# A change to a kernel

A Trainium2 kernel in Tile for eight cores. Each change is traced through the code before it is run; then its result is given, and at the end why.

## The inputs

From the reference program:

~~~python
D_MODEL = 1024
BATCH = 1
SEQ = 256
DEPTH = 2
N_MIXERS = 2
CONV_WIDTH = D_MODEL
CONV_K = 3
N_HEADS = 16
HEAD_DIM = D_MODEL // N_HEADS
ATTN_WIDTH = N_HEADS * HEAD_DIM
MOBA_BLOCK = 256
MOBA_TOPK = 3
Q_CHUNK = 64
N_CONV_LAYERS = (DEPTH + 1) // 2
N_ATTN_LAYERS = DEPTH // 2
EPS = 1e-6
NEG = -1e30
kernel_name = "hybrid_shortconv_moba_gated"
_drawn_inputs = setup_float32
def setup_float32(seed: int = 0) -> dict:
    key = jax.random.key(0)
    ks = jax.random.split(key, 10)
    f32 = jnp.float32
    x = jax.random.normal(ks[0], (BATCH, SEQ, D_MODEL), f32)
    norm_g = 1.0 + 0.02 * jax.random.normal(ks[1], (DEPTH, D_MODEL), f32)
    conv_w_in = jax.random.normal(ks[2], (N_CONV_LAYERS, D_MODEL, 4 * CONV_WIDTH), f32) * D_MODEL ** -0.5
    conv_w = jax.random.normal(ks[3], (N_CONV_LAYERS, CONV_K, CONV_WIDTH), f32) * CONV_K ** -0.5
    conv_w_out = jax.random.normal(ks[4], (N_CONV_LAYERS, CONV_WIDTH, D_MODEL), f32) * CONV_WIDTH ** -0.5
    attn_w_in = jax.random.normal(ks[5], (N_ATTN_LAYERS, D_MODEL, 4 * ATTN_WIDTH), f32) * D_MODEL ** -0.5
    q_norm_g = 1.0 + 0.02 * jax.random.normal(ks[6], (N_ATTN_LAYERS, HEAD_DIM), f32)
    k_norm_g = 1.0 + 0.02 * jax.random.normal(ks[7], (N_ATTN_LAYERS, HEAD_DIM), f32)
    attn_w_out = jax.random.normal(ks[8], (N_ATTN_LAYERS, ATTN_WIDTH, D_MODEL), f32) * ATTN_WIDTH ** -0.5
    return {"x": x, "norm_g": norm_g, "conv_w_in": conv_w_in, "conv_w": conv_w,
            "conv_w_out": conv_w_out, "attn_w_in": attn_w_in, "q_norm_g": q_norm_g,
            "k_norm_g": k_norm_g, "attn_w_out": attn_w_out}
def setup_float32(seed=0):
    import zlib
    import numpy as np
    out = dict(_drawn_inputs(seed))
    spreads = {}
    factors = {'q_norm_g': 8.0, 'k_norm_g': 8.0}
    for name, (base, spread) in spreads.items():
        noise = np.random.default_rng([zlib.crc32(name.encode()), seed]).standard_normal(out[name].shape)
        drawn = base * np.exp(spread * noise) if base else spread * noise
        out[name] = __import__('jax').numpy.asarray(drawn.astype(out[name].dtype))
    for name, factor in factors.items():
        out[name] = (out[name] * factor).astype(out[name].dtype)
    return out
def setup_inputs():
    return {k: jnp.asarray(v).astype(jnp.bfloat16) for k, v in setup_float32(0).items()}
~~~

## The kernel

This version passes the check below. Lines that stand in the diff are not repeated here, as marked.

~~~python
# ... lines 1 to 3 stand in the diff
BF = mybir.dt.bfloat16
F16 = mybir.dt.float16
# ... lines 6 to 263 stand in the diff
                for k in range(8):
                    nc.tensor.matmul(pf[:], lhsT=o_all[t][:, k], rhs=wao[:, k], start=(k == 0), stop=(k == 7))
                nc.vector.tensor_tensor(out=fo[:], in0=pf[:], in1=ht[t][:], op=OP.add)
                gather(fin[t], fo[:])
                nc.sync.dma_start(out=out[T[t], :], in_=fin[t][:].rearrange("p r c -> p (r c)"))
~~~

## The check

Each version is built for the chip and then run in the instruction-level simulator with its race detector on. The run must end, and the outputs must be finite and agree with the reference within bounds. A version can fail by a data race, a semaphore race, a deadlock, NaN or inf, wrong values, a read of memory that it has not written, or a refusal by the build. The simulator fills memory that was never written with NaN and refuses most reads of bytes that still belong to an earlier tile. Tile gives a tile its slot at its first write; tiles of one tag take their slots in the order in which the code first writes them, while other ready work may be reordered; a deadlock over slots is found when the kernel is built.

## Change 1, to the kernel above

~~~diff
--- before.py
+++ after.py
@@ -1,3 +1,4 @@
+import ml_dtypes
 import numpy as np
 import concourse.bass as bass
 from concourse import mybir
@@ -6,258 +7,370 @@
 F32 = mybir.dt.float32
 AF = mybir.ActivationFunctionType
 OP = mybir.AluOpType
+AX = mybir.AxisListType.X
 SYNC = mybir.DependencyInfo(mybir.DependencyClass.Sync, mybir.DependencyReason.DATA)
 EPS = 1e-6
 NEG = -1e30
 GROUPS = [list(range(8))]
 COLS = ("core_a", "core_b", "hbm")
+CK = 1536
 def input_shard_spec():
     return {
         "conv_w": (None, None, COLS),
         "conv_w_out": (None, None, COLS),
         "attn_w_out": (None, None, COLS),
     }
+def _split3(a):
+    a = np.asarray(a, np.float64)
+    parts = []
+    for _ in range(3):
+        p = a.astype(ml_dtypes.bfloat16)
+        parts.append(p.astype(np.float64))
+        a = a - parts[-1]
+    return np.stack(parts)
+def _alibi_rows():
+    slopes = 2.0 ** (-8.0 * np.arange(1, 17) / 16)
+    out = np.zeros((8, 6, CK))
+    pos = np.arange(256)
+    for r in range(8):
+        c = out[r]
+        c[0:3, 0:256], c[3:6, 0:256] = pos, 1.0
+        c[0:3, 768:1024], c[3:6, 768:1024] = 1.0, pos
+        for h in range(2):
+            s = float(np.float32(slopes[2 * r + h]))
+            for t in range(2):
+                o = 256 + t * 256 + h * 128
+                c[0:3, o:o + 128] = _split3(np.full(128, s))
+                c[3:6, o:o + 128] = _split3(-s * pos[t * 128:t * 128 + 128])
+            o = 1024 + h * 256
+            c[0:3, o:o + 256] = _split3(s * pos)
+            c[3:6, o:o + 256] = _split3(np.full(256, -s))
+    return out.reshape(48, CK).astype(ml_dtypes.bfloat16)
 def kernel(tc, ins, outs):
     nc = tc.nc
     x, out = ins["x"][0], outs[0][0]
-    slopes_np = 2.0 ** (-8.0 * np.arange(1, 17) / 16)
-    slopes_d = nc.inline_tensor(slopes_np.astype(np.float32).reshape(8, 2), name="alibi_slopes")
+    alibi_d = nc.inline_tensor(_alibi_rows(), name="alibi_rows")
     T = [slice(0, 128), slice(128, 256)]
     with (
         tc.sbuf_pool(name="const", bufs=1) as cp,
         tc.sbuf_pool(name="work", bufs=1) as wp,
-        tc.psum_pool(name="ps", bufs=8) as pp,
+        tc.psum_pool(name="pw", bufs=1) as pw,
+        tc.psum_pool(name="ps", bufs=7) as pp,
     ):
         def ps(shape, dtype=F32, name="ps"):
             return pp.tile(shape, dtype, name=name, tag="ps")
-        nc.scalar.preload_act_table_set("natural_log_exp_and_others")
         xt = [wp.tile([128, 1024], BF, name=f"xt{i}") for i in range(2)]
         xo = wp.tile([128, 2, 128], BF, name="xo")
         wc = [wp.tile([128, 8, 128], BF, name=f"wc{j}") for j in range(4)]
-        wa = [wp.tile([128, 8, 128], BF, name=f"wa{j}") for j in range(4)]
+        wqk = [wp.tile([128, 8, 128], BF, name=f"wqk{j}") for j in range(2)]
+        wvz = wp.tile([128, 8, 2, 128], BF, name="wvz")
         wco = wp.tile([128, 8, 128], BF, name="wco")
         wao = wp.tile([128, 8, 128], BF, name="wao")
-        slo = cp.tile([128, 2], F32, name="slo")
-        stage = cp.tile([24, 128], BF, name="stage")
-        for tb in range(2):
-            nc.scalar.dma_start(out=xt[tb][:], in_=x[T[tb], :])
-        pid = nc.sync.partition_id()
-        w_in = ins["conv_w_in"][0].rearrange("(k p) (j n) -> p k j n", p=128, j=4)
-        a_in = ins["attn_w_in"][0].rearrange("(k p) (j n) -> p k j n", p=128, j=4)
-        def load_w(dst, src, j, h):
-            return nc.sync.dma_start(out=dst[j][:, 4 * h:4 * h + 4],
-                                     in_=src[:, 4 * h:4 * h + 4, j, bass.ds(pid * 128, 128)])
-        for j in (1, 2):
-            for h in range(2):
-                load_w(wc, w_in, j, h)
-        nc.sync.dma_start(out=slo[:], in_=slopes_d[bass.ds(pid, 1), :].broadcast_to([128, 2]))
-        for j in (3, 0):
-            for h in range(2):
-                load_w(wc, w_in, j, h)
-        nc.sync.dma_start(out=xo[:], in_=x.rearrange("(b p) c -> p b c", p=128)[:, :, bass.ds(pid * 128, 128)])
-        nc.sync.dma_start(out=wco[:], in_=ins["conv_w_out"][0].rearrange("(k p) c -> p k c", p=128))
-        wa_dma = {}
-        for j in (0, 1):
-            for h in range(2):
-                wa_dma[j, h] = load_w(wa, a_in, j, h)
-        for j in (2, 3):
-            for h in range(2):
-                wa_dma[j, h] = load_w(wa, a_in, j, h)
-        nc.sync.dma_start(out=wao[:], in_=ins["attn_w_out"][0].rearrange("(k p) c -> p k c", p=128))
-        nc.gpsimd.dma_start(out=stage[0:16, :], in_=ins["norm_g"].rearrange("l (k c) -> (l k) c", c=128))
-        nc.gpsimd.dma_start(out=stage[16:19, :], in_=ins["conv_w"][0])
-        for i, n in enumerate(("q_norm_g", "k_norm_g")):
-            for h in range(2):
-                nc.gpsimd.dma_start(out=stage[19 + i:20 + i, 64 * h:64 * h + 64], in_=ins[n][:, :])
-        ident = cp.tile([128, 128], BF, name="ident")
-        nc.gpsimd.memset(ident[:], 0.0)
-        nc.gpsimd.affine_select(out=ident[:], in_=ident[:], compare_op=OP.not_equal, fill=1.0,
-                                base=0, pattern=[[-1, 128]], channel_multiplier=1)
-        ident16 = cp.tile([128, 128], F16, name="ident16")
-        nc.vector.tensor_copy(out=ident16[:], in_=ident[:])
-        identf = cp.tile([128, 128], F32, name="identf")
-        nc.vector.tensor_copy(out=identf[:], in_=ident[:])
-        ones_f = cp.tile([128, 128], F32, name="ones_f")
-        nc.vector.memset(ones_f[:], 1.0)
-        ones_h = cp.tile([128, 128], BF, name="ones_h")
-        nc.vector.memset(ones_h[:], 0.0)
-        nc.vector.memset(ones_h[0:64, 0:64], 1.0 / 64)
-        nc.vector.memset(ones_h[64:128, 64:128], 1.0 / 64)
-        eps_t = cp.tile([128, 1], F32, name="eps_t")
-        nc.vector.memset(eps_t[:], EPS)
-        up = wp.tile([128, 258], F32, name="up")
-        nc.vector.memset(up[:, 0:2], 0.0)
-        dist = cp.tile([128, 2, 256], F32, name="dist")
-        nc.gpsimd.iota(dist[:], pattern=[[-128, 2], [1, 256]], base=0, channel_multiplier=-1,
-                       allow_small_or_imprecise_dtypes=True)
-        bias = [cp.tile([128, 2, 256], F32, name=f"bias{h}") for h in range(2)]
-        for h in range(2):
-            nc.vector.tensor_scalar(out=bias[h][:], in0=dist[:], scalar1=slo[:, h:h + 1], scalar2=None, op0=OP.mult)
-            nc.gpsimd.affine_select(out=bias[h][:], in_=bias[h][:], compare_op=OP.is_ge, fill=NEG,
-                                    base=0, pattern=[[128, 2], [-1, 256]], channel_multiplier=1)
-        pst = ps([128, 24], BF, name="pst")
-        nc.tensor.transpose(pst[:, 0:21], stage[0:21, :], ident[0:21, 0:21])
-        cst = cp.tile([128, 24], F32, name="cst")
-        nc.vector.tensor_copy(out=cst[:, 0:21], in_=pst[:, 0:21])
-        gqk = cp.tile([128, 1], F32, name="gqk")
-        nc.vector.tensor_scalar(out=gqk[:], in0=cst[:, 19:20], scalar1=cst[:, 20:21], scalar2=0.125, op0=OP.mult, op1=OP.mult)
+        ck = cp.tile([6, CK], BF, name="ck")
+        gst = cp.tile([16, 128], BF, name="gst")
+        cst_in = cp.tile([5, 128], BF, name="cst_in")
         y_all = [wp.tile([128, 8, 128], BF, name=f"y_all{t}") for t in range(2)]
         h_all = [wp.tile([128, 8, 128], BF, name=f"h_all{t}") for t in range(2)]
         o_all = [wp.tile([128, 8, 128], BF, name=f"o_all{t}") for t in range(2)]
         fin = [wp.tile([128, 8, 128], BF, name=f"fin{t}") for t in range(2)]
         ss_all = wp.tile([128, 8, 2], F32, name="ss_all")
-        with tc.collective(replica_groups=GROUPS, sems=9,
-                           shared_outs=[t[:] for t in y_all + h_all + o_all + fin] + [ss_all[:]]) as cc:
+        nc.scalar.preload_act_table_set("natural_log_exp_and_others")
+        with (
+            tc.collective(replica_groups=GROUPS, sems=9,
+                          shared_outs=[t[:] for t in y_all + h_all + o_all + fin] + [ss_all[:]]) as cc,
+            tc.manual_schedule(),
+        ):
             sem_i = iter(cc.sems)
-            def gather(dst, src, pat="R p f -> S p R f"):
+            def gather(dst, src, pat="R p f -> S p R f", **sizes):
                 s = next(sem_i)
-                inc = cc.remote_dma_broadcast_einops(dst[:], src, remote_sem=s, repeat=pat)
+                inc = cc.remote_dma_broadcast_einops(dst[:], src, remote_sem=s, repeat=pat, **({"sizes": sizes} if sizes else {}))
                 return cc.wait_inc(s, inc, acquire=[dst[:]])
+            SPREAD = "R (q k) f -> S (R q) k f"
+            for tb in range(2):
+                nc.scalar.dma_start(out=xt[tb][:], in_=x[T[tb], :])
+            nc.scalar.dma_start(out=gst[:], in_=ins["norm_g"].rearrange("l (k c) -> (l k) c", c=128))
+            pid = nc.sync.partition_id()
+            pid_p = nc.gpsimd.partition_id()
+            w_in = ins["conv_w_in"][0].rearrange("(k p) (j n) -> p k j n", p=128, j=4)
+            a_in = ins["attn_w_in"][0].rearrange("(k p) (j n) -> p k j n", p=128, j=4)
+            KH = [slice(0, 4), slice(4, 8)]
+            for j in (1, 2, 3, 0):
+                for h in KH:
+                    nc.sync.dma_start(out=wc[j][:, h], in_=w_in[:, h, j, bass.ds(pid * 128, 128)])
+            g1bf = cp.tile([128, 1], BF, name="g1bf")
+            nc.sync.dma_start(out=g1bf[:], in_=ins["norm_g"][1, bass.ds(pid * 128, 128)].rearrange("(p o) -> p o", o=1))
+            nc.sync.dma_start(out=wco[:], in_=ins["conv_w_out"][0].rearrange("(p k) c -> p k c", k=8))
+            nc.sync.dma_start(out=ck[:], in_=alibi_d[bass.ds(pid * 6, 6), :])
+            late = []
+            for j in (0, 1):
+                for h in KH:
+                    late.append(nc.sync.dma_start(out=wqk[j][:, h], in_=a_in[:, h, j, bass.ds(pid * 128, 128)]))
+            ident = cp.tile([128, 128], BF, name="ident")
+            nident = cp.tile([128, 128], BF, name="nident")
+            ident16 = cp.tile([128, 128], F16, name="ident16")
+            wz = cp.tile([128, 512], BF, name="wz")
+            nc.vector.memset(wz[:], 0.0)
+            for tile_, val in ((ident, 1.0), (nident, -1.0)):
+                nc.gpsimd.memset(tile_[:], 0.0)
+                nc.gpsimd.affine_select(out=tile_[:], in_=tile_[:], compare_op=OP.not_equal, fill=val,
+                                        base=0, pattern=[[-1, 128]], channel_multiplier=1)
+                if val > 0:
+                    nc.gpsimd.dma_start(out=cst_in[0:3, :], in_=ins["conv_w"][0])
+                    for i, n in enumerate(("q_norm_g", "k_norm_g")):
+                        nc.gpsimd.dma_start(out=cst_in[3 + i:4 + i, :].rearrange("o (h c) -> o h c", h=2),
+                                            in_=ins[n][:, :].unsqueeze(1).broadcast_to([1, 2, 64]))
+            mask_s = cp.tile([128, 128], BF, name="mask_s")
+            mask_t = cp.tile([128, 128], BF, name="mask_t")
+            for m, c in ((mask_s, 1), (mask_t, -1)):
+                nc.gpsimd.memset(m[:], 0.0)
+                nc.gpsimd.affine_select(out=m[:], in_=m[:], compare_op=OP.is_ge, fill=NEG,
+                                        base=0, pattern=[[-c, 128]], channel_multiplier=c)
+            for t in range(2):
+                nc.gpsimd.tensor_copy(out=xo[:, t], in_=xt[t][:, bass.ds(pid_p * 128, 128)])
+            ones_h = cp.tile([128, 128], BF, name="ones_h")
+            nc.vector.memset(ones_h[:], 0.0)
+            nc.vector.memset(ones_h[0:64, 0:64], 1.0 / 64)
+            nc.vector.memset(ones_h[64:128, 64:128], 1.0 / 64)
+            ones_c = cp.tile([128, 1], F32, name="ones_c")
+            nc.vector.memset(ones_c[:], 1.0)
+            eps_t = cp.tile([128, 1], F32, name="eps_t")
+            nc.vector.memset(eps_t[:], EPS)
+            up = wp.tile([128, 258], F32, name="up")
+            nc.vector.memset(up[:, 0:2], 0.0)
+            v = [wp.tile([128, 2, 65], BF, name=f"v{t}") for t in range(2)]
+            for t in range(2):
+                nc.vector.memset(v[t][:, :, 64:65], 1.0)
+            nc.vector.tensor_copy(out=ident16[:], in_=ident[:])
+            warm = pw.tile([128, 512], F32, name="warm")
+            def warm_up(n, cols=512):
+                for _ in range(n):
+                    nc.tensor.matmul(warm[:, 0:cols], lhsT=wz[:, 0:128], rhs=wz[:, 0:cols], start=True, stop=True)
+            warm_up(8)
+            ssh = wp.tile([128, 2, 2], F32, name="ssh")
             ssq = wp.tile([128, 2], F32, name="ssq")
-            junk = wp.tile([128, 1024], BF, name="junk")
+            junk = wp.tile([128, 2, 512], BF, name="junk")
             rs0 = wp.tile([128, 2], F32, name="rs0")
             lnx = wp.tile([128, 2], F32, name="lnx")
             xs = [wp.tile([128, 1024], F16, name=f"xs{i}") for i in range(2)]
-            xT = [wp.tile([128, 8, 128], F16, name=f"xT{i}") for i in range(2)]
-            for tb in range(2):
+            xT = wp.tile([128, 8, 256], F16, name="xT")
+            def half_ssq(tb):
+                nc.scalar.activation(out=junk[:, 0], in_=xt[tb][:, 0:512], func=AF.Square, accum_out=ssh[:, tb, 0:1])
+                nc.vector.tensor_tensor_reduce(out=junk[:, 1], in0=xt[tb][:, 512:1024], in1=xt[tb][:, 512:1024], scale=1.0,
+                                               scalar=0.0, op0=OP.mult, op1=OP.add, accum_out=ssh[:, tb, 1:2])
+            def inv_rms(tb):
                 c = slice(tb, tb + 1)
-                nc.scalar.activation(out=junk[:], in_=xt[tb][:], func=AF.Square, accum_out=ssq[:, c])
+                nc.vector.tensor_tensor(out=ssq[:, c], in0=ssh[:, tb, 0:1], in1=ssh[:, tb, 1:2], op=OP.add)
                 nc.scalar.activation(out=lnx[:, c], in_=ssq[:, c], func=AF.Ln, scale=1.0 / 1024, bias=eps_t[:])
                 nc.scalar.activation(out=rs0[:, c], in_=lnx[:, c], func=AF.Exp, scale=-0.5)
-                nc.vector.tensor_scalar(out=xs[tb][:], in0=xt[tb][:], scalar1=rs0[:, c], scalar2=None, op0=OP.mult)
-                pt = ps([128, 8, 128], F16, name=f"pt{tb}")
-                for k in range(8):
-                    nc.tensor.transpose(pt[:, k], xs[tb][:, k * 128:(k + 1) * 128], ident16[:])
-                nc.vector.tensor_tensor(out=xT[tb][:, 0:5], in0=pt[:, 0:5],
-                                        in1=cst[:, 0:5].unsqueeze(2).broadcast_to([128, 5, 128]), op=OP.mult)
-                for k in range(5, 8):
-                    nc.scalar.activation(out=xT[tb][:, k], in_=pt[:, k], func=AF.Copy, scale=cst[:, k:k + 1])
-            pj = [ps([128, 256], name=f"pj{j}") for j in range(4)]
-            for j in (1, 2, 3, 0):
-                for tb in range(2):
-                    for k in range(8):
-                        nc.tensor.matmul(pj[j][:, T[tb]], lhsT=wc[j][:, k], rhs=xT[tb][:, k],
-                                         start=(tb == 0 and k == 0), stop=(k == 7), skip_group_check=True)
-            pb, pc, pv, pz = pj
+            def scale_x(tb):
+                for h in range(2):
+                    hs = slice(512 * h, 512 * h + 512)
+                    nc.vector.tensor_scalar(out=xs[tb][:, hs], in0=xt[tb][:, hs], scalar1=rs0[:, tb:tb + 1], scalar2=None, op0=OP.mult)
+            half_ssq(0)
+            inv_rms(0)
+            half_ssq(1)
+            pst = ps([128, 24], BF, name="pst")
+            g2x = cp.tile([128, 8, 2], BF, name="g2x")
+            gf = cp.tile([128, 8], F32, name="gf")
+            nc.tensor.transpose(pst[:, 0:16], gst[:], ident[0:16, 0:16])
+            scale_x(0)
+            nc.vector.tensor_copy(out=g2x[:], in_=pst[:, 0:8].unsqueeze(2).broadcast_to([128, 8, 2]))
+            nc.vector.tensor_copy(out=gf[:], in_=pst[:, 0:8])
+            inv_rms(1)
+            pt = [ps([128, 8, 128], F16, name=f"pt{tb}") for tb in range(2)]
+            def transpose_x(tb):
+                for k in range(8):
+                    nc.tensor.transpose(pt[tb][:, k], xs[tb][:, k * 128:(k + 1) * 128], ident16[:])
+            def evac_x(tb):
+                nv = 6
+                for a, b in ((0, 4), (4, nv)):
+                    nc.vector.tensor_tensor(
+                        out=xT[:, a:b, T[tb]].rearrange("p k (a b) -> p k a b", b=2),
+                        in0=pt[tb][:, a:b].rearrange("p k (a b) -> p k a b", b=2),
+                        in1=g2x[:, a:b].unsqueeze(2).broadcast_to([128, b - a, 64, 2]), op=OP.mult)
+                for k in range(nv, 8):
+                    nc.scalar.activation(out=xT[:, k, T[tb]], in_=pt[tb][:, k], func=AF.Copy, scale=gf[:, k:k + 1])
+            warm_up(2)
+            transpose_x(0)
+            scale_x(1)
+            evac_x(0)
+            warm_up(1)
+            transpose_x(1)
+            evac_x(1)
+            psc = pst[:, 16:24]
+            nc.tensor.transpose(psc[:, 0:5], cst_in[:], ident[0:5, 0:5])
+            cst = cp.tile([128, 5], F32, name="cst")
+            nc.vector.tensor_copy(out=cst[:], in_=psc[:, 0:5])
+            gqk = cp.tile([128, 1], F32, name="gqk")
+            nc.vector.tensor_scalar(out=gqk[:], in0=cst[:, 3:4], scalar1=cst[:, 4:5], scalar2=0.125, op0=OP.mult, op1=OP.mult)
+            g1own = cp.tile([128, 1], F32, name="g1own")
+            pc, pv, pz, pb = [ps([128, 256], name=f"pj{j}") for j in (1, 2, 3, 0)]
+            def proj(p, j, ks, cols, first, last):
+                for k in ks:
+                    nc.tensor.matmul(p[:, cols], lhsT=wc[j][:, k], rhs=xT[:, k, cols], start=first and k == ks[0],
+                                     stop=last and k == ks[-1], skip_group_check=True)
+            K8 = list(range(8))
+            ALL = slice(0, 256)
+            proj(pc, 1, K8, T[0], True, True)
+            proj(pv, 2, K8, T[0], True, True)
+            proj(pc, 1, K8, T[1], False, True)
+            proj(pv, 2, K8, T[1], False, True)
+            proj(pz, 3, K8, ALL, True, True)
+            proj(pb, 0, K8[:4], T[0], True, False)
+            proj(pb, 0, K8[:4], T[1], False, False)
+            proj(pb, 0, K8[4:], T[0], False, True)
+            proj(pb, 0, K8[4:], T[1], False, True)
             cs = wp.tile([128, 256], F32, name="cs")
             zs = wp.tile([128, 256], F32, name="zs")
             a0 = wp.tile([128, 256], F32, name="a0")
-            nc.scalar.copy(out=cs[:], in_=pc[:])
-            nc.vector.tensor_tensor(out=up[:, 2:258], in0=cs[:], in1=pv[:], op=OP.mult)
-            nc.vector.tensor_scalar(out=a0[:], in0=up[:, 0:256], scalar1=cst[:, 16:17], scalar2=None, op0=OP.mult)
-            nc.vector.scalar_tensor_tensor(out=a0[:], in0=up[:, 1:257], scalar=cst[:, 17:18], in1=a0[:], op0=OP.mult, op1=OP.add)
-            nc.vector.scalar_tensor_tensor(out=a0[:], in0=up[:, 2:258], scalar=cst[:, 18:19], in1=a0[:], op0=OP.mult, op1=OP.add)
-            def silu_gate(e, z, zin):
-                nc.vector.tensor_scalar(out=e, in0=zin, scalar1=-44.0, scalar2=None, op0=OP.max)
+            def sigmoid(e):
                 nc.scalar.activation(out=e, in_=e, func=AF.Exp, scale=-1.0)
                 nc.scalar.activation(out=e, in_=e, func=AF.Ln, bias=1.0)
                 nc.scalar.activation(out=e, in_=e, func=AF.Exp, scale=-1.0)
-            silu_gate(zs[:], None, pz[:])
-            nc.vector.tensor_tensor(out=zs[:], in0=zs[:], in1=pz[:], op=OP.mult)
+            nc.scalar.copy(out=cs[:], in_=pc[:])
+            nc.vector.tensor_tensor(out=up[:, 2:258], in0=cs[:], in1=pv[:], op=OP.mult)
+            nc.vector.tensor_scalar(out=a0[:], in0=up[:, 0:256], scalar1=cst[:, 0:1], scalar2=None, op0=OP.mult)
+            nc.vector.scalar_tensor_tensor(out=a0[:], in0=up[:, 1:257], scalar=cst[:, 1:2], in1=a0[:], op0=OP.mult, op1=OP.add)
+            nc.vector.tensor_scalar(out=zs[:], in0=pz[:], scalar1=-44.0, scalar2=None, op0=OP.max)
+            nc.vector.scalar_tensor_tensor(out=a0[:], in0=up[:, 2:258], scalar=cst[:, 2:3], in1=a0[:], op0=OP.mult, op1=OP.add)
+            nc.vector.tensor_tensor(out=a0[:], in0=a0[:], in1=pz[:], op=OP.mult)
+            sigmoid(zs[:])
             nc.vector.tensor_tensor(out=a0[:], in0=a0[:], in1=zs[:], op=OP.mult)
             y = [wp.tile([128, 128], BF, name=f"y{t}") for t in range(2)]
-            for t in range(2):
-                nc.vector.tensor_tensor(out=y[t][:], in0=a0[:, T[t]], in1=pb[:, T[t]], op=OP.mult)
-                gather(y_all[t], y[t][:])
+            y_op = []
+            for t in range(2):
+                y_op.append(nc.vector.tensor_tensor(out=y[t][:], in0=a0[:, T[t]], in1=pb[:, T[t]], op=OP.mult))
+                gather(y_all[t], y[t][:], SPREAD, k=8)
+            nc.vector.tensor_copy(out=g1own[:], in_=g1bf[:])
             hT = [wp.tile([128, 128], BF, name=f"hT{t}") for t in range(2)]
             ht = [wp.tile([128, 128], F32, name=f"ht{t}") for t in range(2)]
+            sq1 = [wp.tile([128, 128], F32, name=f"sq1{t}") for t in range(2)]
             ssp = wp.tile([128, 2], F32, name="ssp")
-            sqj = wp.tile([128, 128], F32, name="sqj")
-            g1own = cp.tile([128, 1], F32, name="g1own")
-            g1bf = cp.tile([128, 1], BF, name="g1bf")
-            nc.sync.dma_start(out=g1bf[:], in_=ins["norm_g"][1, bass.ds(pid * 128, 128)].rearrange("(p o) -> p o", o=1))
-            nc.vector.tensor_copy(out=g1own[:], in_=g1bf[:])
-            for t in range(2):
-                ph = ps([128, 128], name=f"ph{t}")
-                nc.tensor.matmul(ph[:], lhsT=xo[:, t], rhs=ident[:], start=True, stop=False)
-                for k in range(8):
-                    nc.tensor.matmul(ph[:], lhsT=wco[:, k], rhs=y_all[t][:, k], start=False, stop=(k == 7))
-                nc.vector.tensor_scalar(out=hT[t][:], in0=ph[:], scalar1=g1own[:], scalar2=None, op0=OP.mult)
+            ph = [ps([128, 128], name=f"ph{t}") for t in range(2)]
+            pht = [ps([128, 128], name=f"pht{t}") for t in range(2)]
+            pss = ps([128, 2], name="pss")
+            for t in range(2):
+                nc.tensor.matmul(ph[t][:], lhsT=xo[:, t], rhs=ident[:], start=True, stop=False)
+                nc.tensor.matmul(pht[t][:], lhsT=ident[:], rhs=xo[:, t], start=True, stop=False)
+            sst0 = ps([128, 2, 2, 128], name="sst0")
+            s1 = ps([128, 2, 256], name="s1")
+            def mm(o, l, r, start=False, stop=False):
+                return nc.tensor.matmul(o, lhsT=l, rhs=r, start=start, stop=stop, skip_group_check=True)
+            two = [128, 2, 128]
+            rhs_t = ck[:, 256:768].rearrange("p (t h q) -> p t h q", t=2, h=2)
+            rhs_s = ck[:, 1024:1536].rearrange("p (h k) -> p h k", h=2)
+            mm(sst0[:, 0], ck[:, 768:896], rhs_s[:, :, 0:128], start=True)
+            mm(sst0[:, 0], ident[:], mask_s[:].unsqueeze(1).broadcast_to(two))
+            mm(sst0[:, 1], ck[:, 0:128], rhs_t[:, 0])
+            mm(sst0[:, 1], ident[:], mask_t[:].unsqueeze(1).broadcast_to(two))
+            mm(s1[:], ck[:, 896:1024], rhs_s, start=True)
+            mm(s1[:, :, 128:256], ident[:], mask_s[:].unsqueeze(1).broadcast_to(two))
+            warm_up(5)
+            for t in range(2):
+                for k in range(8):
+                    nc.tensor.matmul(ph[t][:], lhsT=wco[:, k], rhs=y_all[t][:, k], start=False, stop=(k == 7))
+                nc.vector.tensor_scalar(out=hT[t][:], in0=ph[t][:], scalar1=g1own[:], scalar2=None, op0=OP.mult)
                 gather(h_all[t], hT[t][:])
-            for t in range(2):
-                pht = ps([128, 128], name=f"pht{t}")
-                nc.tensor.matmul(pht[:], lhsT=ident[:], rhs=xo[:, t], start=True, stop=False)
-                for k in range(8):
-                    nc.tensor.matmul(pht[:], lhsT=y_all[t][:, k], rhs=wco[:, k], start=False, stop=(k == 7))
-                nc.scalar.activation(out=sqj[:], in_=pht[:], func=AF.Square, accum_out=ssp[:, t:t + 1])
-                nc.vector.tensor_copy(out=ht[t][:], in_=pht[:])
+                nc.scalar.activation(out=sq1[t][:], in_=ph[t][:], func=AF.Square)
+            for t in range(2):
+                mm(pss[:, t:t + 1], sq1[t][:], ones_c[:], start=(t == 0), stop=True)
+            nc.vector.tensor_copy(out=ssp[:], in_=pss[:])
             gather(ss_all, ssp[:])
+            for t in range(2):
+                for k in range(8):
+                    nc.tensor.matmul(pht[t][:], lhsT=y_all[t][:, k], rhs=wco[:, k], start=False, stop=(k == 7))
+                nc.vector.tensor_copy(out=ht[t][:], in_=pht[t][:])
+            st1 = ps([128, 2, 2, 128], name="st1")
+            mm(st1[:, :, 0], ck[:, 0:128], rhs_t[:, 1], start=True)
+            mm(st1[:, :, 1], ck[:, 128:256], rhs_t[:, 1])
+            mm(st1[:, :, 1], ident[:], mask_t[:].unsqueeze(1).broadcast_to(two))
+            warm_up(3)
+            for j in (2, 3):
+                for h in KH:
+                    late.append(nc.sync.dma_start(out=wvz[:, h, j - 2], in_=a_in[:, h, j, bass.ds(pid * 128, 128)]))
+            late.append(nc.sync.dma_start(out=wao[:], in_=ins["attn_w_out"][0].rearrange("(p k) c -> p k c", k=8)))
+            qk = [ps([128, 4, 128], name=f"qk{t}") for t in range(2)]
+            pvz = ps([128, 2, 2, 128], name="pvz")
+            for t in range(2):
+                for j in range(2):
+                    for k in range(8):
+                        mm(qk[t][:, j], wqk[j][:, k], h_all[t][:, k], start=(j == 0 and k == 0), stop=(k == 7))
             msc = wp.tile([128, 2], F32, name="msc")
-            nc.vector.tensor_reduce(out=msc[:], in_=ss_all[:].rearrange("p r t -> p t r"), axis=mybir.AxisListType.X, op=OP.add)
+            mse = wp.tile([128, 2], BF, name="mse")
+            scol = wp.tile([128, 2], F32, name="scol")
+            nc.vector.tensor_reduce(out=msc[:], in_=ss_all[:].rearrange("p r t -> p t r"), axis=AX, op=OP.add)
             nc.vector.tensor_scalar(out=msc[:], in0=msc[:], scalar1=1.0 / 1024, scalar2=EPS, op0=OP.mult, op1=OP.add)
-            scol = wp.tile([128, 2], F32, name="scol")
+            nc.vector.tensor_scalar(out=mse[:], in0=msc[:], scalar1=EPS, scalar2=None, op0=OP.mult)
             nc.scalar.activation(out=scol[:], in_=msc[:], func=AF.Ln)
             nc.scalar.activation(out=scol[:], in_=scol[:], func=AF.Exp, scale=-0.5)
-            dms = wp.tile([128, 2, 128], F32, name="dms")
-            pms = ps([128, 256], name="pms")
-            for t in range(2):
-                nc.vector.tensor_scalar(out=dms[:, t], in0=identf[:], scalar1=msc[:, t:t + 1], scalar2=None, op0=OP.mult)
-                nc.tensor.matmul(pms[:, T[t]], lhsT=ones_f[:], rhs=dms[:, t], start=(t == 0), stop=True, skip_group_check=True)
-            ms = wp.tile([128, 256], F32, name="ms")
-            nc.vector.tensor_copy(out=ms[:], in_=pms[:])
-            srow = wp.tile([128, 256], F32, name="srow")
-            nc.scalar.activation(out=srow[:], in_=ms[:], func=AF.Ln)
-            nc.scalar.activation(out=srow[:], in_=srow[:], func=AF.Exp, scale=-0.5)
-            qkn = [wp.tile([128, 2, 128], F16, name=f"qkn{t}") for t in range(2)]
-            v = [wp.tile([128, 128], BF, name=f"v{t}") for t in range(2)]
-            g2 = [wp.tile([128, 128], F32, name=f"g2{t}") for t in range(2)]
+            s2 = [wp.tile([128, 2, 128], BF, name=f"s2{t}") for t in range(2)]
+            r = [wp.tile([128, 2, 128], F32, name=f"r{t}") for t in range(2)]
+            qn = [wp.tile([128, 128], F16, name=f"qn{t}") for t in range(2)]
+            kn = wp.tile([128, 256], F16, name="kn")
+            for t in range(2):
+                nc.scalar.activation(out=s2[t][:], in_=qk[t][:, 0:2], func=AF.Square)
+                mm(qk[t][:, 2:4], mse[:, t:t + 1].broadcast_to([128, 128]), ident[:].unsqueeze(1).broadcast_to(two))
+                mm(qk[t][:, 2:4], ones_h[:], s2[t][:], stop=True)
+            for t in range(2):
+                nc.scalar.activation(out=r[t][:], in_=qk[t][:, 2:4], func=AF.Ln)
+                nc.scalar.activation(out=r[t][:], in_=r[t][:], func=AF.Exp, scale=-0.5)
+                nc.vector.scalar_tensor_tensor(out=qn[t][:], in0=qk[t][:, 0], scalar=gqk[:], in1=r[t][:, 0], op0=OP.mult, op1=OP.mult)
+                nc.vector.tensor_tensor(out=kn[:, T[t]], in0=qk[t][:, 1], in1=r[t][:, 1], op=OP.mult)
+            for t in range(2):
+                for k in range(8):
+                    mm(pvz[:, t], h_all[t][:, k], wvz[:, k], start=(t == 0 and k == 0), stop=(k == 7))
+            z2 = wp.tile([128, 2, 128], F32, name="z2")
+            g2 = wp.tile([128, 2, 128], F32, name="g2")
+            HS = [slice(0, 64), slice(64, 128)]
+            def heads(a):
+                return a.rearrange("p (h d) -> p h d", h=2)
+            def vz(t):
+                s = scol[:, t:t + 1]
+                nc.vector.tensor_scalar(out=v[t][:, :, 0:64], in0=heads(pvz[:, t, 0]), scalar1=s, scalar2=None, op0=OP.mult)
+                nc.vector.tensor_scalar(out=z2[:, t], in0=pvz[:, t, 1], scalar1=s, scalar2=-44.0, op0=OP.mult, op1=OP.max)
+            mx = [[wp.tile([128, 1], BF, name=f"mx{t}{h}") for h in range(2)] for t in range(2)]
+            S = [[sst0[:, 0, h] for h in range(2)], [s1[:, h] for h in range(2)]]
+            ST = [[sst0[:, 1, h:h + 1] for h in range(2)], [st1[:, h] for h in range(2)]]
+            pT = [[wp.tile([128, t + 1, 128], BF, name=f"pT{t}{h}") for h in range(2)] for t in range(2)]
+            rinv = [[wp.tile([128, 1], F32, name=f"rinv{t}{h}") for h in range(2)] for t in range(2)]
             y2 = [wp.tile([128, 128], BF, name=f"y2{t}") for t in range(2)]
-            for t in range(2):
-                pqk = ps([128, 2, 128], name=f"pqk{t}")
-                for j in range(2):
-                    for k in range(8):
-                        nc.tensor.matmul(pqk[:, j], lhsT=wa[j][:, k], rhs=h_all[t][:, k],
-                                         start=(j == 0 and k == 0), stop=(k == 7), skip_group_check=True)
-                s2 = wp.tile([128, 2, 128], BF, name=f"s2{t}")
-                nc.scalar.activation(out=s2[:], in_=pqk[:], func=AF.Square)
-                pr = ps([128, 2, 128], name=f"pr{t}")
-                nc.tensor.matmul(pr[:], lhsT=ones_h[:], rhs=s2[:], start=True, stop=True)
-                r = wp.tile([128, 2, 128], F32, name=f"r{t}")
-                nc.vector.scalar_tensor_tensor(out=r[:], in0=ms[:, T[t]].unsqueeze(1).broadcast_to([128, 2, 128]), scalar=EPS,
-                                               in1=pr[:], op0=OP.mult, op1=OP.add)
-                nc.scalar.activation(out=r[:], in_=r[:], func=AF.Ln)
-                nc.scalar.activation(out=r[:], in_=r[:], func=AF.Exp, scale=-0.5)
-                nc.vector.scalar_tensor_tensor(out=qkn[t][:, 0], in0=pqk[:, 0], scalar=gqk[:], in1=r[:, 0], op0=OP.mult, op1=OP.mult)
-                nc.vector.tensor_tensor(out=qkn[t][:, 1], in0=pqk[:, 1], in1=r[:, 1], op=OP.mult)
-                pvv = ps([128, 128], name=f"pvv{t}")
-                for k in range(8):
-                    nc.tensor.matmul(pvv[:], lhsT=h_all[t][:, k], rhs=wa[2][:, k], start=(k == 0), stop=(k == 7))
-                nc.vector.tensor_scalar(out=v[t][:], in0=pvv[:], scalar1=scol[:, t:t + 1], scalar2=None, op0=OP.mult)
-                pzz = ps([128, 128], name=f"pzz{t}")
-                for k in range(8):
-                    nc.tensor.matmul(pzz[:], lhsT=wa[3][:, k], rhs=h_all[t][:, k], start=(k == 0), stop=(k == 7))
-                z2 = wp.tile([128, 128], F32, name=f"z2{t}")
-                nc.vector.tensor_tensor(out=z2[:], in0=pzz[:], in1=srow[:, T[t]], op=OP.mult)
-                silu_gate(g2[t][:], None, z2[:])
-                nc.vector.tensor_tensor(out=g2[t][:], in0=g2[t][:], in1=z2[:], op=OP.mult)
-            for t in range(2):
-                nk = t + 1
-                po = ps([128, 128], name=f"po{t}")
+            y2T = [wp.tile([128, 128], BF, name=f"y2T{t}") for t in range(2)]
+            def scores(t):
                 for h in range(2):
-                    hs = slice(64 * h, 64 * h + 64)
-                    n = 128 * nk
-                    sc = ps([128, 256], name=f"sc{h}{t}")
-                    for kb in range(nk):
-                        nc.tensor.matmul(sc[:, T[kb]], lhsT=qkn[t][hs, 0], rhs=qkn[kb][hs, 1], start=(kb == 0), stop=True, skip_group_check=True)
-                    S = wp.tile([128, 256], F32, name=f"S{h}{t}")
-                    mx = wp.tile([128, 1], F32, name=f"mx{h}{t}")
-                    rsum = wp.tile([128, 1], F32, name=f"rsum{h}{t}")
-                    pe = wp.tile([128, 256], BF, name=f"pe{h}{t}")
-                    dg = wp.tile([128, 128], BF, name=f"dg{h}{t}")
-                    nc.vector.tensor_tensor_reduce(out=S[:, 0:n], in0=sc[:, 0:n], in1=bias[h][:, t, 0:n], scale=-1.0,
-                                                   scalar=3e38, op0=OP.add, op1=OP.min, accum_out=mx[:])
-                    nc.scalar.activation(out=pe[:, 0:n], in_=S[:, 0:n], func=AF.Exp, scale=-1.0, bias=mx[:], accum_out=rsum[:])
-                    nc.vector.reciprocal(out=rsum[:], in_=rsum[:])
-                    nc.vector.tensor_scalar(out=dg[:], in0=ident[:], scalar1=rsum[:], scalar2=None, op0=OP.mult)
-                    pT = ps([128, 2, 128], name=f"pT{h}{t}")
-                    for kb in range(nk):
-                        nc.tensor.matmul(pT[:, kb], lhsT=pe[:, T[kb]], rhs=dg[:], start=(kb == 0), stop=True, skip_group_check=True)
-                    pTs = wp.tile([128, 2, 128], BF, name=f"pTs{h}{t}")
-                    nc.vector.tensor_copy(out=pTs[:, 0:nk], in_=pT[:, 0:nk])
-                    for kb in range(nk):
-                        nc.tensor.matmul(po[hs, :], lhsT=v[kb][:, hs], rhs=pTs[:, kb], start=(kb == 0), stop=(kb == nk - 1), skip_group_check=True)
-                    nc.vector.tensor_tensor(out=y2[t][hs, :], in0=po[hs, :], in1=g2[t][hs, :], op=OP.mult)
-                gather(o_all[t], y2[t][:])
+                    mm(S[t][h], qn[t][HS[h]], kn[HS[h], 0:128 * (t + 1)], stop=True)
+                    for kb in range(t + 1):
+                        mm(ST[t][h][:, kb], kn[HS[h], T[kb]], qn[t][HS[h]])
+            def softmax(t):
+                for h in range(2):
+                    nc.vector.tensor_reduce(out=mx[t][h][:], in_=S[t][h], axis=AX, op=OP.max)
+                    mm(ST[t][h], mx[t][h][:].broadcast_to([128, 128]),
+                       nident[:].unsqueeze(1).broadcast_to([128, t + 1, 128]), stop=True)
+                    nc.scalar.activation(out=pT[t][h][:], in_=ST[t][h], func=AF.Exp)
+            def attend(t, po, yT):
+                for h in range(2):
+                    for kb in range(t + 1):
+                        mm(po[:, h], pT[t][h][:, kb], v[kb][:, h], start=(kb == 0), stop=(kb == t))
+                    nc.vector.reciprocal(out=rinv[t][h][:], in_=po[:, h, 64:65])
+                    nc.vector.scalar_tensor_tensor(out=y2[t][:, HS[h]], in0=po[:, h, 0:64], scalar=rinv[t][h][:],
+                                                   in1=g2[:, t, HS[h]], op0=OP.mult, op1=OP.mult)
+                nc.tensor.transpose(yT[:], y2[t][:], ident[:])
+                nc.vector.tensor_copy(out=y2T[t][:], in_=yT[:])
+                gather(o_all[t], y2T[t][:], SPREAD, k=8)
+            po0 = ps([128, 2, 65], name="po0")
+            scores(0)
+            scores(1)
+            softmax(0)
+            vz(0)
+            vz(1)
+            softmax(1)
+            sigmoid(z2[:])
+            for t in range(2):
+                nc.vector.scalar_tensor_tensor(out=g2[:, t], in0=pvz[:, t, 1], scalar=scol[:, t:t + 1], in1=z2[:, t], op0=OP.mult, op1=OP.mult)
+            yT0 = ps([128, 128], BF, name="yT0")
+            attend(0, po0, yT0)
+            po1 = ps([128, 2, 65], name="po1")
+            yT1 = ps([128, 128], BF, name="yT1")
+            attend(1, po1, yT1)
             for t in range(2):
                 pf = ps([128, 128], name=f"pf{t}")
                 fo = wp.tile([128, 128], BF, name=f"fo{t}")
~~~

### Trace

1. Hunks in order.
- Header: `ml_dtypes`, `AX`, `CK`, and `_alibi_rows` building a [48,1536] bf16 table.
- Pools: `pw` takes 1 bank and `ps` takes 7 slots of one tag.
- Loads: `ck`, `gst` and `cst_in` replace `slo` and `stage`; `wco` and `wao` become "(p k) c"; `wvz` is loaded late; `xo` becomes a GpSimd copy.
- Scheduling: everything after the opening of the collective sits under `tc.manual_schedule()`.
- Layer 1: split square sums, paired-column `evac_x`, reordered `proj`, `SPREAD` gathers, square sums by matmul.
- Layer 2: bias and mask are preloaded into `sst0`, `s1` and `st1`; scores are accumulated in both orientations; v gains a ones column; output is token-major, then transposed.

2. PSUM space and slots. `warm` [128,512] F32 is one bank, and 1 + 7 = 8. First writes run pst, pt0, pt1, pc, pv, pz, pb (7 held), then ph0, pht0, ph1, pht1, sst0, s1, pss, st1, qk0, qk1, pvz, po0, yT0, po1, yT1, pf0, pf1. ph0, pht0 and ph1 together need pst, pt0 and pt1; pst's last reader is the `cst` copy. pht1 needs the `cs` copy of pc, s1 needs `a0*pz`, and pss needs the y[1] product with pb. None of these depends on a later TensorE instruction. st1 follows both reads of ph0 (`hT`, `sq1`). At pvz the live set is sst0, s1, st1, qk0, qk1, pvz; po0 makes seven. yT0 needs qk0 or qk1, last read for `qn`/`kn`, before `scores`. No slot cycle appears.

3. Semaphores. `sems=9`; the gathers are y 2, h 2, ss 1, o 2, fin 2, which makes 9. Each takes its own semaphore.

4. Does `SPREAD` match the weights? Local channel q*8+k of rank R lands at partition R*16+q, index k. Global channel R*128+q*8+k equals (R*16+q)*8+k, the row that "(p k) c" puts at p,k. The source walk q then k is plain partition order, so it can collapse to one partition step. How the helper emits it is not printed.

5. Layer 1 values. g2x and gf hold rows 0 to 7 of `gst`, the layer-0 gains. `cst` columns 0:3 are conv taps and columns 3 and 4 the q and k gains; the old indices 16 to 20 became 0 to 4 everywhere. The transpose of 5 bf16 columns zeroes the half-word at column 21, inside the 24-wide pst and unused. `proj(pc, 1, K8, T[1], False, True)` has no start, but the T[0] start cleared the whole bank's bits, so its first write overwrites. pb's T[0] and T[1] halves follow the same rule, as the Trainium skill's PSUM page describes.

6. Square sums. `sq1` is [channel, token]; against `ones_c` it gives [token,1]. pss column 1 carries no start and finds clear bits. ss_all is per token, summed over ranks, as `scol` wants. `half_ssq` writes ssh halves 0 and 1 before `inv_rms` adds them.

7. Norm of q and k. In `qk[t]`, columns 0:2 hold q and k; columns 2:4 first receive EPS*msc by the ident matmul, then the head mean from `ones_h`. That is m + eps*ms, the old `r` expression. ACT reads columns 0:2 of the same bank before TensorE writes 2:4; Tile orders two engines on a bank.

8. Bias. At S: rows 0:3 give 1·s·k and rows 3:6 give pos·(−s), so s(k−q). At ST: k·s − s·q, equal. `mask_s` keeps p ≥ j; `mask_t` keeps j ≥ p. Positions up to 255 are exact in bf16, and s is split in three. The bf16 `mx` is subtracted from numerator and denominator alike, since column 64 of v sums the same pT; its rounding cancels. NEG yields exp = 0.

9. Score accumulation, by hand. `scores(0)`, h=0: `mm(S[t][h], qn[t][HS[h]], kn[HS[h], 0:128 * (t + 1)], stop=True)` uses partitions 0:64 and writes sst0[:,0,0]; the ST matmul writes sst0[:,1,0], also from 0:64. h=1: operands at 64:128 write sst0[:,0,1] and sst0[:,1,1]. `sst0` is 2*2*128*4 = 2048 bytes, one bank. So four adjacent matmuls go to one bank on all four quadrants, two from row tile 0 and two from row tile 64.

10. Is anything ordering the h=0 and h=1 writes? Operands qn[0] and kn are ready for both, so no wait falls between them. They are on one TensorE queue, and Tile gives that pair queue order only. The Trainium skill's TensorE page says matmuls of different row groups run concurrently, starting about 4 ns apart. Its PSUM page says different row tiles may not access one bank at the same time, that software must keep them apart, and that such writes raise a collision at four or more columns. These have 128 columns. In the removed code, `sc = ps([128, 256], name=f"sc{h}{t}")` gave each head its own bank; the new layout removes that.

11. `scores(1)`: h=0 writes s1[:,0], st1[:,0,0], st1[:,0,1] from row tile 0; h=1 then writes s1[:,1] and st1[:,1,·] from row tile 64. st1 meets two row tiles with one s1 matmul between, so the exposure repeats. The 6-row bias matmuls start at row 0, as the 128-row ones do, so between these there is no pair of different row tiles.

12. Remaining places. `po[:, 1]` starting clears bits after `po[:, 0]` is complete. Vector operands such as `a0*pz`, and po with g2, name one PSUM tensor each. pvz columns are token-major and scaled by scol[:, t]; `z2` is clamped at −44 before `sigmoid`. y2T returns to channel-major before the spread gather. wvz and wao loads precede their first matmuls and are whole. The step-0 `lhsT` broadcasts are plain free-dim steps.

13. Weighing. Arithmetic, slots and semaphores close. What stays open is step 9: two row tiles accumulate into the single sst0 bank with only queue order between them, and again in st1. By the stated rule that is a PSUM bank conflict on every schedule, met at `scores(0)`. The doubt is whether the detector sees concurrency inside one engine's queue; if it does not, the values come out right. The forecast is a data race, with a pass as the close alternative.

Verdict before the run: it fails with a data race (chance of passing: 47 in 100).

### Result

The version failed with a data race.

~~~text
concourse.bass_interp.WorkerRaceCondition: Worker process crashed during simulation: 1 (exit code 1), 2 (exit code 1), 3 (exit code 1), 4 (exit code 1), 5 (exit code 1), 6 (exit code 1), 7 (exit code 1), 8 (exit code 1)
Worker 1 raised bass_rust.PsumBankConflict: PSUM bank conflict (core 0): PE WRITE(sst0_373) and the earlier PE WRITE(sst0_373) both use PSUM bank 4, partitions 0-31, and nothing orders them: the earlier instruction is PE instruction #386 and engine PE is only synchronized with PE instructions through #346. PSUM collision: two Tensor Engine matmuls from different row tiles (stationary operands at SBUF partitions 0 and 64, tiling mode 64x128) write the same PSUM bank quadrant (partitions 0-127 and 0-127) without ordering. The PE array runs different row tiles of one tiling mode concurrently; on  [cut]
Prior Instruction I-545 :  PE Matmult out=[dt.float32@sst0_373_set+256:[[512, 128], [1, 128]]] in=[dt.float16@qn0_492_set:[[128, 64], [1, 128]], dt.float16@kn_494_set:[[256, 64], [1, 128]]] start_tensor_calc=False stop_tensor_calc=False tile_size=(64, 128) tile_position=(0, 0) ldweights=False  layer=timed_kernel
Current Instruction I-546 :  PE Matmult out=[dt.float32@sst0_373_set+128:[[512, 128], [1, 128]]] in=[dt.float16@kn_494_set+16384:[[256, 64], [1, 128]], dt.float16@qn0_492_set+8192:[[128, 64], [1, 128]]] start_tensor_calc=False stop_tensor_calc=True tile_size=(64, 128) tile_position=(64, 0) ldweights=False  layer=timed_kernel
Prior Instruction Traceback:
File "kernel.py", line 360, in kernel
scores(0)
File "kernel.py", line 342, in scores
mm(ST[t][h][:, kb], kn[HS[h], T[kb]], qn[t][HS[h]])
File "kernel.py", line 258, in mm
return nc.tensor.matmul(o, lhsT=l, rhs=r, start=start, stop=stop, skip_group_check=True)
Curr
~~~

## Trying a fix

Steps 9 and 10 found it: I-545, head 0's `ST` matmul at row 0, and I-546, head 1's `S` matmul at row 64, share `sst0` unordered. Zero-padded q with full 128-row operands removes the row tiles, keeps the packed banks, and covers step 11's `s1` and `st1`.

~~~diff
--- before.py
+++ after.py
@@ -306,5 +306,7 @@
             s2 = [wp.tile([128, 2, 128], BF, name=f"s2{t}") for t in range(2)]
             r = [wp.tile([128, 2, 128], F32, name=f"r{t}") for t in range(2)]
-            qn = [wp.tile([128, 128], F16, name=f"qn{t}") for t in range(2)]
+            qn = [wp.tile([128, 2, 128], F16, name=f"qn{t}") for t in range(2)]
+            for t in range(2):
+                nc.vector.memset(qn[t][:], 0.0)
             kn = wp.tile([128, 256], F16, name="kn")
             for t in range(2):
@@ -315,5 +317,6 @@
                 nc.scalar.activation(out=r[t][:], in_=qk[t][:, 2:4], func=AF.Ln)
                 nc.scalar.activation(out=r[t][:], in_=r[t][:], func=AF.Exp, scale=-0.5)
-                nc.vector.scalar_tensor_tensor(out=qn[t][:], in0=qk[t][:, 0], scalar=gqk[:], in1=r[t][:, 0], op0=OP.mult, op1=OP.mult)
+                for h, hs in enumerate((slice(0, 64), slice(64, 128))):
+                    nc.vector.scalar_tensor_tensor(out=qn[t][hs, h], in0=qk[t][hs, 0], scalar=gqk[hs, :], in1=r[t][hs, 0], op0=OP.mult, op1=OP.mult)
                 nc.vector.tensor_tensor(out=kn[:, T[t]], in0=qk[t][:, 1], in1=r[t][:, 1], op=OP.mult)
             for t in range(2):
@@ -338,7 +341,7 @@
             def scores(t):
                 for h in range(2):
-                    mm(S[t][h], qn[t][HS[h]], kn[HS[h], 0:128 * (t + 1)], stop=True)
+                    mm(S[t][h], qn[t][:, h], kn[:, 0:128 * (t + 1)], stop=True)
                     for kb in range(t + 1):
-                        mm(ST[t][h][:, kb], kn[HS[h], T[kb]], qn[t][HS[h]])
+                        mm(ST[t][h][:, kb], kn[:, T[kb]], qn[t][:, h])
             def softmax(t):
                 for h in range(2):
~~~

Every score matmul now contracts 128 partitions from row 0, so no two row tiles meet in `sst0`, `s1` or `st1`. The other head's rows are zeroed by the `memset` and add nothing, so the sums keep their values. The extra SBUF is 256 bytes per partition for each `qn`, and PSUM is unchanged. The half-partition Vector operands all start at one quadrant. The remaining risk is a fault in softmax or the output path that the crash hid. Chance of passing: 84 in 100.

The patched version passed the check.

The pass confirms that full-height score matmuls close the conflict in `sst0`, `s1` and `st1`, with values in bounds; no chip ran it. This cures the fault and keeps the packed banks. It gives up the 64-row operands, and with them any overlap of the two heads' row tiles, and adds two `memset` calls and two more Vector writes for `qn`. A bank per head, as `sc` had, is another place to mend.

## Why change 1 failed

The deciding rule stands in the Trainium skill's PSUM page and in the message: different row tiles may not write one bank quadrant at once, even at disjoint columns, and software must order them. Before the change, `sc` gave each head its own slot, hence its own bank. A chip would be harmed too: the PSUM page reports error 1004, measured at four or more columns, and these matmuls write 128 or more.

The trace in hindsight. The forecast was right. Steps 9 and 10 decided it, and they hold. The result settles step 13's doubt: the detector does see concurrency inside one engine's queue. Step 11's further exposure was not reached, because the simulation stopped at `scores(0)`. That step lists the `s1` writes but says only of `st1` that it meets two row tiles; `s1` is one bank too and takes both in `scores(1)`. The patched version frees all three banks of it, since both heads' operands now start at partition 0. Step 4 rested on the gather helper's unprinted lowering, and said so.

To carry over. When a change packs several heads' matmul outputs into one PSUM bank, compare the start partitions of their stationary operands. If these fall in different row tiles of one tiling mode and the outputs share a quadrant, queue order on TensorE does not keep the writes apart, even at disjoint columns.
